# A change to a kernel

A Trainium2 kernel in Tile. Each change is traced through the code before it is run; then its result is given, and at the end why.

## The reference

~~~python
import numpy as np
def setup_inputs():
    m, k, n = 4096, 4096, 4096
    return {
        "a": np.random.randn(m, k).astype(np.float32),
        "b": np.random.randn(k, n).astype(np.float32),
        "alpha": np.float32(0.01),
    }
def reference(a: np.ndarray, b: np.ndarray, alpha: np.float32) -> np.ndarray:
    x = np.matmul(a, b)
    return np.where(x > 0, x, alpha * x)
import numpy as _np_drawn
_drawn = setup_inputs
def setup_inputs():
    _np_drawn.random.seed(242238721)
    return _drawn()
~~~

## The kernel

This version passes the check below.

~~~python
from contextlib import ExitStack
import concourse.bass as bass
import concourse.tile as tile
from concourse import mybir
from concourse._compat import with_exitstack
from concourse.masks import make_identity
P = 128
DT = mybir.dt.float16
BF16 = mybir.dt.bfloat16
FP32 = mybir.dt.float32
U32 = mybir.dt.uint32
SQUARE = mybir.ActivationFunctionType.Square
I32 = mybir.dt.int32
ADD = mybir.AluOpType.add
SUB = mybir.AluOpType.subtract
MULT = mybir.AluOpType.mult
MAX = mybir.AluOpType.max
MIN = mybir.AluOpType.min
LE = mybir.AluOpType.is_le
GE = mybir.AluOpType.is_ge
X = mybir.AxisListType.X
XY = mybir.AxisListType.XY
KC = 8
KW = KC * P
KU = 4
RUNS = [2, 1]
NT = 512
MT = 4
RM = MT * P
TURNS = [[0], [0, 1], [1, 2, 3], [2, 3]]
CACHED = 2
EVEN = 4.0
GREATEST = 1e7
LEAST = 1.0
@with_exitstack
def kernel_body(
    ctx: ExitStack,
    tc: tile.TileContext,
    a: bass.AP,
    b: bass.AP,
    alpha,
    out: bass.AP,
):
    nc = tc.nc
    M, K = a.shape
    K2, N = b.shape
    assert K == K2 == KU * KW
    alpha = float(alpha)
    G = M // (2 * RM)
    J = N // (2 * NT)
    small_pool = ctx.enter_context(tc.tile_pool(name="small", bufs=1))
    a_pool = ctx.enter_context(tc.tile_pool(name="ablk", bufs=2))
    x_pool = ctx.enter_context(tc.tile_pool(name="x", bufs=3))
    b_pool = ctx.enter_context(tc.tile_pool(name="bblk", bufs=2))
    a16_pool = ctx.enter_context(tc.tile_pool(name="a16", bufs=3))
    c_pool = ctx.enter_context(tc.tile_pool(name="c", bufs=2))
    dram_pool = ctx.enter_context(tc.tile_pool(name="kept", bufs=1, space=bass.MemoryType.DRAM))
    psum_pool = ctx.enter_context(tc.tile_pool(name="psum", bufs=1, space=bass.MemoryType.PSUM))
    ident = small_pool.tile([P, P], DT, name="ident")
    make_identity(nc, ident)
    ctx.enter_context(tc.manual_schedule())
    w = small_pool.tile([P, NT], DT, name="w")
    nc.vector.memset(w, 0.0)
    x = small_pool.tile([P, 8], FP32, name="x")
    nc.vector.memset(x, 0.0)
    b_two = [x_pool.tile([P, KC // 2, 2 * NT], FP32, name="b_in", tag="x") for _ in range(2)]
    b_in = [b_two[c // 4][:, c % 4, :] for c in range(KC)]
    a_in = x_pool.tile([P, MT, KW], FP32, name="a_in", tag="x")
    per = KC // RUNS[0]
    src = b[:per * P, :2 * NT].rearrange("(p c) n -> p c n", p=P)
    half = per * P // 2
    nc.sync.dma_start(a_in[:, 0, :half], a[:P, :half])
    nc.scalar.dma_start(a_in[:, 0, half:2 * half], a[:P, half:2 * half])
    nc.scalar.dma_start(b_in[0][:, :NT], src[:, 0, :NT])
    nc.sync.dma_start(b_in[0][:, NT:], src[:, 0, NT:])
    nc.scalar.activation(x, x, SQUARE)
    wp = psum_pool.tile([P, NT], FP32, name="wp", tag="ps3")
    for _ in range(11):
        nc.tensor.matmul(wp, w[:, :P], w, start=True, stop=True)
    at = {}
    bt = {}
    def new_a(g, h, u):
        if (g, h, u) not in at:
            tag = f"a{h + 1}{u // 2 + 1}"
            at[g, h, u] = a_pool.tile([P, KC // 2, RM, 2], DT, name=tag, tag=tag)
        return at[g, h, u]
    def new_b(j, u, nt):
        if (j, u, nt) not in bt:
            tag = f"b{u // 2 + 1}{nt + 1}"
            bt[j, u, nt] = b_pool.tile([P, KC, NT], DT, name=tag, tag=tag)
        return bt[j, u, nt]
    def load_a(row, k0, kw, tiles, to, dt=DT):
        kc = kw // P
        held = []
        def fetch():
            a16 = a16_pool.tile([P, 4 * tiles, kw // 4], dt, name="a16")
            for q in range(4):
                src = a[row:row + tiles * P, k0 + q * kw // 4:k0 + (q + 1) * kw // 4]
                nc.gpsimd.dma_start(a16[32 * q:32 * q + 32], src.rearrange("(g i) w -> i g w", i=32))
            held.append(a16)
        def turn(t0=0, t1=tiles):
            parts = to(t0, t1)
            n = kc // 2 // len(parts)
            src = (held[0][:, 4 * t0:4 * t1, :].rearrange("p g w -> p (g w)").bitcast(U32)
                   .rearrange("p (g j c) -> p g c j", j=32, c=kc // 2))
            for i, part in enumerate(parts):
                nc.vector.transpose(
                    part.rearrange("p c m e -> p c (m e)").bitcast(U32)
                    .rearrange("p c (g i) -> p g c i", i=32),
                    src[:, :, i * n:(i + 1) * n, :],
                )
        return fetch, turn
    def pieces_a(g, h, u, urgent=False):
        if u >= 2 or g:
            return [whole_half(g, h, mt, u // 2) for mt in range(MT) if u % 2 == 0]
        tiles = 2 * RUNS[u]
        kw = KW // RUNS[u]
        def piece(mt, tiles, r):
            def to(t0, t1):
                rows = slice((mt + t0) * P, (mt + t1) * P)
                return [new_a(g, h, u)[:, r * kw // P // 2:(r + 1) * kw // P // 2, rows, :]]
            row = ((g * 2 + h) * MT + mt) * P
            return load_a(row, u * KW + r * kw, kw, tiles, to)
        pieces = [piece(mt, tiles, r) for mt in range(0, MT, tiles) for r in range(RUNS[u])]
        if urgent:
            pieces[:1] = [piece(mt, 2, 0) for mt in range(0, MT, 2)]
        return pieces
    def whole_half(g, h, mt, half):
        def to(t0, t1):
            rows = slice((mt + t0) * P, (mt + t1) * P)
            return [new_a(g, h, 2 * half + k)[:, :, rows, :] for k in range(2)]
        return load_a(((g * 2 + h) * MT + mt) * P, half * 2 * KW, 2 * KW, 1, to)
    def rows_of(mat, u, c, wide, whole):
        if u >= 2 or whole:
            per = 2 * KC
            k0 = u // 2 * 2 * KW
            c += u % 2 * KC
        else:
            per = KC // RUNS[u]
            k0 = u * KW + c // per * per * P
        return mat[k0:k0 + per * P, :].rearrange("(p c) n -> p c n", p=P)[:, c % per:c % per + wide, :]
    def b_rows(j, u, c, wide, nt=None, whole=False):
        n0 = j * 2 * NT + (nt or 0) * NT
        return rows_of(b[:, n0:n0 + (2 * NT if nt is None else NT)], u, c, wide, whole)
    def load_b(j, u, c, wide, nt):
        nc.gpsimd.dma_start(new_b(j, u, nt)[:, c:c + wide, :], b_rows(j, u, c, wide, nt))
    def place(g, h, mt, j, nt):
        row = ((g * 2 + h) * MT + mt) * P
        col = (j * 2 + nt) * NT
        return out[row:row + P, col:col + NT]
    def plain(t):
        return t.rearrange("p c m e -> p (c m e)").rearrange("p (c m) -> p c m", c=KC)
    def a_cols(t, c, mt, is_plain=False):
        rows = slice(mt * P, (mt + 1) * P)
        return plain(t)[:, c, rows] if is_plain else t[:, c // 2, rows, c % 2]
    def new_bank(i):
        return psum_pool.tile([P, NT], FP32, name="ps", tag=f"ps{i}")
    stats = small_pool.tile([P, 3, 2, 16], FP32, name="stats")
    nc.gpsimd.memset(stats[:, 0], 0.0)
    nc.gpsimd.memset(stats[:, 1], 3e38)
    nc.gpsimd.memset(stats[:, 2], 0.0)
    class Measure:
        def __init__(self, which, parts, pairs, room=None):
            self.which, self.parts, self.pairs, self.room = which, parts, pairs, room
            self.held = []
        def place(self, n):
            if self.room is not None:
                return self.room[:, n]
            return a16_pool.tile([P, 2048], BF16, name="sq", tag="a16")
        def square(self, n):
            to = self.place(n)
            nc.scalar.activation(to, self.parts[n], SQUARE)
            self.held.append(to)
        def begin(self):
            for n in range(3):
                self.square(n)
        def end(self):
            total, *more = self.held
            nc.vector.tensor_add(total, total, more[0])
            self.square(3)
            nc.vector.tensor_add(total, total, more[1])
            nc.vector.tensor_add(total, total, self.held[3])
            fold(self.which, total, self.place(2), self.pairs)
    class MeasureApart(Measure):
        def load(self):
            self.loaded = [self.fetch(n) for n in range(3)]
        def fetch(self, n):
            to = self.place(n)
            half, nt, jb = self.parts
            nc.gpsimd.dma_start(
                to.bitcast(DT).rearrange("p (c n) -> p c n", n=NT),
                b_rows(jb, 2 * half + n // 2, n % 2 * 4, 4, nt))
            return to
        def square(self, n):
            to = self.loaded[n] if n < 3 else self.fetch(n)
            nc.scalar.activation(to, to.bitcast(DT), SQUARE)
            self.held.append(to)
    def fold(which, total, turned, pairs, weight=1.0):
        n = 1024
        nc.vector.tensor_add(total[:, :n], total[:, :n], total[:, n:2 * n])
        if not pairs:
            n = 512
            nc.vector.tensor_add(total[:, :n], total[:, :n], total[:, n:2 * n])
        nc.vector.transpose(turned[:, :n].bitcast(U32), total[:, :n].bitcast(U32))
        r = small_pool.tile([P, 16], FP32, name="r")
        if pairs:
            nc.vector.tensor_reduce(r, turned[:, :n].rearrange("p (b k) -> p b k", k=64), axis=X, op=ADD)
        else:
            nc.vector.tensor_reduce(
                r.rearrange("p (b e) -> p b e", e=2),
                turned[:, :n].rearrange("p (b k e) -> p b e k", k=32, e=2), axis=X, op=ADD)
        if weight != 1.0:
            nc.vector.tensor_scalar(r, r, weight, None, op0=MULT)
        for n, op in enumerate((MAX, MIN, ADD)):
            nc.vector.tensor_tensor(stats[:, n, which], stats[:, n, which], r, op)
    class MeasureFirst(Measure):
        def end(self):
            for pairs, n in ((False, 0), (True, 2)):
                if n:
                    self.square(3)
                total = self.held[n]
                nc.vector.tensor_add(total, total, self.held[n + 1])
                fold(self.which, total, self.held[n + 1], pairs, 2.0)
    def halves(t):
        t = t.rearrange("p x y -> p (x y)") if len(t.shape) == 3 else t.rearrange("p c m e -> p (c m e)")
        return [t[:, :2048], t[:, 2048:]]
    def mm(ps, h, u, mt, nt, c, first, last):
        nc.tensor.matmul(
            ps, a_cols(at[0, h, u], c, mt, (h, u) == (0, 0)), bt[0, u, nt][:, c, :],
            start=first, stop=last,
        )
    steps = [
        (t // 2, t % 2, u, i == 0, i == len(turn) - 1)
        for t, turn in enumerate(TURNS)
        for i, u in enumerate(turn)
    ]
    fetches = []
    turns = []
    new = []
    seen = {0}
    for i, (_, h, u, _, _) in enumerate(steps):
        made = pieces_a(0, h, u, i == 1) if i else []
        more = []
        if u not in seen:
            more = [lambda u=u, c=c, nt=nt: load_b(0, u, c, 2, nt)
                    for c in range(0, KC, 2) for nt in range(2)]
        seen.add(u)
        new.append(bool(more))
        fetches.append([fetch for fetch, _ in made] + more)
        turns.append([turn for _, turn in made])
    part = {}
    stores = []
    def leaky(t):
        nc.vector.scalar_tensor_tensor(t, t, alpha, t, op0=MULT, op1=MAX if alpha <= 1 else MIN)
    def spill(t, h, mt, banks):
        for nt in range(2):
            kept = part[h][:, mt, nt * NT:(nt + 1) * NT]
            if t == 0:
                if nt:
                    nc.vector.tensor_copy(kept, banks[mt, nt])
                else:
                    nc.scalar.copy(kept, banks[mt, nt])
            else:
                nc.vector.tensor_add(kept, banks[mt, nt], kept)
        if t:
            kept = part[h][:, mt, :]
            leaky(kept)
            row = (h * MT + mt) * P
            if h == 0:
                nc.sync.dma_start(out[row:row + P, :2 * NT], kept)
            else:
                stores.append((out[row:row + P, :2 * NT], kept))
    runs = RUNS[0]
    rw = per * P
    a_rounded = a_pool.tile([P, MT, KW], DT, name="a_rounded", tag="a22")
    order = [("b", 0), ("a", 0, 0, 1), ("a", 1, 0, 1), ("a", 2, 0, 1), ("a", 3, 0, 1)]
    order += [("b", 1), ("b", 2), ("a", 0, 1, 2), ("b", 3), ("a", 2, 1, 1), ("a", 3, 1, 1)]
    order += [("b", c) for c in range(4, KC)]
    for what, i, *more in order:
        if what == "a":
            r, tiles = more
            k = slice(r * rw, (r + 1) * rw)
            src = a[i * P:(i + tiles) * P, k].rearrange("(t p) k -> p t k", p=P)
            if (i, r) != (0, 0):
                nc.sync.dma_start(a_in[:, i:i + tiles, k], src)
        elif i:
            nc.sync.dma_start(b_in[i], b_rows(0, 0, i, 1)[:, 0, :])
    a0 = new_a(0, 0, 0)
    both = []
    def round_a(i, r, tiles):
        k = slice(r * rw, (r + 1) * rw)
        nc.vector.tensor_copy(a_rounded[:, i:i + tiles, k], a_in[:, i:i + tiles, k])
    def turn_a(i, r, tiles):
        k = slice(r * rw, (r + 1) * rw)
        shared = r and tiles == 1
        if shared and i == MT - 1:
            turned = both.pop()
        else:
            tag = "ps7" if r else f"ps{4 + i}"
            turned = psum_pool.tile([P, per, 2 if r else 1, P], DT, name="turned", tag=tag)
        if shared and i < MT - 1:
            both.append(turned)
        cols = a_rounded[:, :, k].rearrange("m t (p c) -> m t c p", c=per)
        for t in range(tiles):
            slot = i - (MT - 2) if shared else t
            for c in range(per):
                nc.tensor.transpose(turned[:, c, slot, :], cols[:, i + t, c, :], ident)
        if both:
            return
        first = MT - 2 if shared else i
        to = plain(a0)[:, r * per:(r + 1) * per, first * P:(i + tiles) * P]
        turned = turned.rearrange("p c t m -> p c (t m)")
        copy = nc.vector.tensor_copy if r else nc.scalar.copy
        copy(to, turned)
    def round_b(i):
        for nt, copy in ((0, nc.scalar.copy), (1, nc.vector.tensor_copy)):
            copy(new_b(0, 0, nt)[:, i, :], b_in[i][:, nt * NT:(nt + 1) * NT])
    there = {"a": [], "b": []}
    waiting = []
    late = []
    banks = {}
    open_bank = {"late": False}
    def mm0(mt, c, nt, stop=False):
        if (mt, nt) == (MT - 1, 1) and not open_bank["late"]:
            late.append(c)
            return
        started = (mt, nt) in banks
        if not started:
            banks[mt, nt] = new_bank(2 * mt + nt)
        mm(banks[mt, nt], 0, 0, mt, nt, c, not started, stop)
    def work(keep=0):
        now = waiting[:len(waiting) - keep]
        del waiting[:len(now)]
        for nt in range(2):
            for mt, c in now:
                mm0(mt, c, nt)
    def ahead(n):
        return next(m for m in range(len(order) - n) if order[n + 1 + m][0] == "b")
    round_a(*order[1][1:])
    for n, (what, i, *more) in enumerate(order):
        if what == "a":
            r, tiles = more
            if n > 1:
                round_a(i, r, tiles)
            turn_a(i, r, tiles)
            work(2 if r and ahead(n) else 0)
            there["a"] += [(i + t, r) for t in range(tiles)]
            waiting += [(i + t, c) for t in range(tiles) for c in there["b"] if c // per == r]
        else:
            round_b(i)
            work()
            there["b"].append(i)
            waiting += [(mt, i) for mt, r in there["a"] if i // per == r]
            if n < len(order) - 1:
                work(2 if ahead(n) else 1)
        if (what, i) == ("b", 3):
            nc.gpsimd.tensor_copy(x[:, :1], new_b(0, 0, 0)[:, 3, :1])
        if (what, i) == ("a", MT - 1) and more[0]:
            open_bank["late"] = True
            for c in late:
                mm0(MT - 1, c, 1)
    room = x_pool.tile([P, 4, KC // 2 * RM], BF16, name="room", tag="x")
    part[0] = x_pool.tile([P, MT, 2 * NT], FP32, name="part", tag="x")
    for fetch in fetches[1]:
        fetch()
    for nt in range(2):
        for mt, c in waiting:
            mm0(mt, c, nt, stop=c == KC - 1)
    turns[1][0](0, 1)
    for mt in range(MT):
        spill(0, 0, mt, banks)
        if mt == 0:
            turns[1][0](1, 2)
    turns[1][1]()
    turns[1][2]()
    for fetch in fetches[2]:
        fetch()
    for i in range(1, len(steps)):
        t, h, u, first, last = steps[i]
        head = 0 if not new[i] else KC // 2 if last else KC
        groups = [([(mt, c) for c in range(head) for mt in range(MT)], None)]
        if i == 1:
            head = KC // RUNS[u]
            groups = [([(mt, c) for mt in range(MT) for c in range(head)], None)]
        groups += [([(mt, c) for c in range(head, KC)], mt if last else None) for mt in range(MT)]
        following = turns[i + 1] if i + 1 < len(steps) else []
        where = [0, 3] if len(following) < 4 else range(4)
        if i > 1 and i + 1 < len(steps):
            for fetch in fetches[i + 1]:
                fetch()
        if i == 5:
            for u, nt in ((u, nt) for u in range(2) for nt in range(2)):
                for c in range(0, KC, 4):
                    load_b(1, u, c, 4, nt)
        t, h, u, first, last = steps[i]
        if first:
            banks = {(mt, nt): new_bank(2 * mt + nt) for mt in range(MT) for nt in range(2)}
            if h not in part:
                part[h] = x_pool.tile([P, MT, 2 * NT], FP32, name="part", tag="x")
        for g, (todo, leaves) in enumerate(groups):
            for mt, c in todo:
                for nt in range(2):
                    mm(banks[mt, nt], h, u, mt, nt, c, first and c == 0, last and c == KC - 1)
            for piece, turn in enumerate(following):
                if where[piece] == g:
                    turn()
            if leaves is not None:
                spill(t, h, leaves, banks)
        if i == 5:
            first_measure = Measure(0, halves(at[0, 1, 0]) + halves(at[0, 1, 1]), True, room)
            first_measure.begin()
        if i == 6:
            first_measure.end()
    kept = dram_pool.tile([2, KU * KW, NT], DT, name="kept")
    regions = [(0, j) for j in range(1, J)]
    regions += [(g, j) for g in range(1, G) for j in ([2, 0, 3, 1] if g == 2 else [2, 0, 1, 3])]
    def fetch_b(i, quads):
        if i >= len(regions):
            return
        for half, nt in quads:
            for u in (2 * half, 2 * half + 1):
                fetch_unit(i, u, nt)
    def fetch_unit(i, u, nt):
        g, j = regions[i]
        half = u // 2
        t = b_pool.tile([P, KC, NT], DT, name="b", tag=f"b{half + 1}{nt + 1}")
        have_b[i, u, nt] = t
        if g and j == CACHED:
            nc.sync.dma_start(t, rows_of(kept[nt], u, 0, KC, True))
        else:
            for c in range(0, KC, 4):
                nc.gpsimd.dma_start(t[:, c:c + 4, :], b_rows(j, u, c, 4, nt, g > 0))
            if j == CACHED:
                wide = KC // (RUNS + [1, 1])[u]
                for c in range(0, KC, wide):
                    nc.sync.dma_start(rows_of(kept[nt], u, c, wide, False), t[:, c:c + wide, :])
    have_b = {(0, u, nt): bt[1, u, nt] for u in range(2) for nt in range(2)}
    s = {}
    first_a = at[0, 0, 0]
    def flat(t):
        if t is first_a:
            return plain(t).rearrange("p (c e) m -> p c m e", e=2)
        return t.rearrange("p c m e -> p (c m e)")
    def like(t, other):
        return t if other is first_a else t.rearrange("p c m e -> p (c m e)")
    def a_sum(to, x0, x1, op):
        if x0 is first_a or x1 is first_a:
            f = lambda t: flat(t) if t is first_a else t
        else:
            f = flat
        nc.vector.tensor_tensor(f(to), f(x0), f(x1), op)
    def new_s(g, name):
        t = x_pool.tile([P, 2, KC // 2, RM, 2], DT, name=name, tag="x")
        for k in range(2):
            s[g, name, k] = t[:, k]
        return t
    def sum_a(g, name):
        blk = lambda h, half, k: at[g, h, 2 * half + k]
        if name != "s3" and (g, name, 0) not in s:
            new_s(g, name)
        for k in range(2):
            if name == "s1":
                a_sum(s[g, "s1", k], blk(1, 0, k), blk(1, 1, k), ADD)
            elif name == "s2":
                a_sum(s[g, "s2", k], s[g, "s1", k], blk(0, 0, k), SUB)
            elif name == "s3":
                s[g, "s3", k] = blk(1, 0, k)
                a_sum(s[g, "s3", k], blk(0, 0, k), blk(1, 0, k), SUB)
            else:
                a_sum(s[g, "s4", k], blk(0, 1, k), s[g, "s2", k], SUB)
    def operand(g, name, k):
        if name[0] == "s":
            return s[g, name, k]
        return at[g, int(name[1]) - 1, 2 * (int(name[2]) - 1) + k]
    def b_sum(to, x0, x1, op):
        f = lambda t: t.rearrange("p c n -> p (c n)")
        nc.vector.tensor_tensor(f(to), f(x0), f(x1), op)
    def measure(i, which, x, y, jb=None, room=None):
        if jb is not None:
            return MeasureApart(which, (x, y, jb), False)
        if which:
            tiles = [have_b[i, 2 * x + k, y] for k in range(2)]
        else:
            tiles = [at[regions[i][0], x, 2 * y + k] for k in range(2)]
        parts = halves(tiles[0]) + halves(tiles[1])
        if tiles[0] is first_a:
            return MeasureFirst(which, parts, None)
        return Measure(which, parts, not which, room)
    def judge():
        ends = small_pool.tile([P, 3, 2], FP32, name="ends")
        for n, op in enumerate((MAX, MIN, ADD)):
            nc.vector.tensor_reduce(ends[:, n], stats[:, n], axis=X, op=op)
        lines = dram_pool.tile([P, 6], FP32, name="lines")
        nc.sync.dma_start(lines, ends.rearrange("p n w -> p (n w)"))
        line = a16_pool.tile([1, P * 6], FP32, name="line", tag="a16")
        nc.sync.dma_start(line, lines.rearrange("p k -> (p k)").rearrange("(o k) -> o k", o=1))
        by = line.rearrange("o (p n w) -> o n w p", n=3, w=2)
        most, least, total, ok, more = (
            small_pool.tile([1, 2], FP32, name=name) for name in ("most", "least", "total", "ok", "more"))
        for t, n, op in ((most, 0, MAX), (least, 1, MIN), (total, 2, ADD)):
            nc.vector.tensor_reduce(t, by[:, n], axis=X, op=op)
        nc.vector.tensor_scalar(more, least, EVEN, None, op0=MULT)
        nc.vector.tensor_tensor(ok, most, more, LE)
        for t, limit, op in ((most, GREATEST, LE), (least, LEAST, GE), (total, 1e30, LE)):
            nc.vector.tensor_scalar(more, t, limit, None, op0=op)
            nc.vector.tensor_tensor(ok, ok, more, MULT)
        good = small_pool.tile([1, 1], I32, name="good")
        nc.vector.tensor_tensor(good, ok[:, :1], ok[:, 1:], MULT)
        return good
    A11, A12, A22 = (0, 0, 0), (0, 0, 1), (0, 1, 1)
    B11, B12, B21, B22 = ((1, half, nt) for half in range(2) for nt in range(2))
    MEASURED = {
        (0, 1): (None, [A11], B12, B11), (0, 2): (B21, [B22, A22], B12, A12),
        (1, 2): (None, [A11], None, None), (1, 0): (B21, [B22, A12], None, None),
        (1, 1): (B21, [B22, A22], None, None),
        (2, 2): (None, [A11], None, None), (2, 0): (A12, [B11 + (0,)], None, None),
        (2, 3): (B21, [B22, A22], None, None),
        (3, 2): (None, [A11], None, None), (3, 0): (A12, [A22], None, None),
        (3, 1): (B12 + (0,), [B11 + (1,)], None, None), (3, 3): (B12 + (1,), [B11 + (3,)], None, None),
    }
    PRODUCTS = [("a11", 0, 0), ("a12", 1, 0), ("s2", 0, 0), ("s3", 0, 1), ("s1", 0, 0), ("a22", 1, 0), ("s4", 1, 1)]
    HALF = NT // 2
    kept_s = dram_pool.tile([4, P, KC * HALF], DT, name="kept_s")
    side = 0
    def quarter_a(t):
        return t.rearrange("p (c m e) -> p c m e", m=HALF, e=2)
    def rooms(i):
        two = [b_pool.tile([P, 2, KC * HALF], DT, name="q", tag="b12") for _ in range(2)]
        three = [a16_pool.tile([P, KC * HALF], DT, name="sq4", tag="a16") for _ in range(3)]
        tq = {2: two[0][:, 0], 1: two[0][:, 1], 4: two[1][:, 0]}
        sq = {1: three[0], 2: three[1], 3: three[2], 4: two[1][:, 1]}
        return tq, sq
    def quarters_b(i):
        return {(k, n): have_b[i, 2 + k, 1][:, :, n * HALF:(n + 1) * HALF] for k in range(2) for n in range(2)}
    def quarters_s4(g):
        return {(h, k): s[g, "s4", k][:, :, h * HALF:(h + 1) * HALF, :] for h in range(2) for k in range(2)}
    def sums_b(i, tq):
        y = quarters_b(i)
        f = lambda n: tq[n].rearrange("p (c n) -> p c n", n=HALF)
        tt = nc.vector.tensor_tensor
        tt(y[0, 1], y[1, 1], y[0, 1], SUB)
        tt(f(2), y[0, 1], y[0, 0], ADD)
        tt(f(1), y[1, 1], f(2), SUB)
        tt(f(4), y[1, 0], f(2), SUB)
    def sums_s4(g, sq):
        x = {key: q.rearrange("p c m e -> p c (m e)") for key, q in quarters_s4(g).items()}
        f = lambda n: sq[n].rearrange("p (c m) -> p c m", m=2 * HALF)
        tt = nc.vector.tensor_tensor
        tt(f(1), x[1, 0], x[1, 1], ADD)
        tt(f(2), f(1), x[0, 0], SUB)
        tt(f(3), x[0, 0], x[1, 0], SUB)
        tt(f(4), x[0, 1], f(2), SUB)
        for n in range(4):
            nc.sync.dma_start(kept_s[n], sq[n + 1])
    def next_a(g, h, half):
        made = [p for k in range(2) for p in pieces_a(g, h, 2 * half + k)]
        return made
    for i, (g, j) in enumerate(regions):
        final = i == len(regions) - 1
        turning = i + 1 < len(regions) and regions[i + 1][0] != g
        B = lambda half, nt, k: have_b[i, 2 * half + k, nt]
        ybank = 0 if i % 2 == 0 else 4
        zbank = 4 - ybank
        def product(n, banks, first):
            name, half, nt = PRODUCTS[n]
            todo = [(k, c) for k in range(2) for c in range(KC)]
            order = [(mt, k, c) for k, c in todo for mt in range(MT)]
            if final and n == 6:
                order = [(mt, k, c) for mt in range(MT) for k, c in todo]
            for mt, k, c in order:
                t = operand(g, name, k)
                nc.tensor.matmul(
                    banks[mt], a_cols(t, c, mt, t is first_a), B(half, nt, k)[:, c, :],
                    start=first and (k, c) == (0, 0), stop=(k, c) == (1, KC - 1), skip_group_check=not first,
                )
        def new_c(side):
            pairs = [c_pool.tile([P, 2, NT], FP32, name="c", tag=f"c{side}") for _ in range(2)]
            return pairs, [pairs[mt // 2][:, mt % 2, :] for mt in range(MT)]
        def keep(banks, side):
            _, kept = new_c(side)
            for mt in range(MT):
                nc.scalar.copy(kept[mt], banks[mt])
            return kept
        def quarters_product(i, y, acc, other, tq, sq):
            pairs, kept = new_c(side)
            block = lambda r, n: pairs[r][:, :, n * HALF:(n + 1) * HALF]
            b = quarters_b(i)
            x = quarters_s4(g)
            f = lambda n: tq[n].rearrange("p (c n) -> p c n", n=HALF)
            into = lambda bank: [bank[:, m * HALF:(m + 1) * HALF] for m in range(2)]
            onto = lambda r, n: [y[2 * r + m][:, n * HALF:(n + 1) * HALF] for m in range(2)]
            pair = lambda bank: bank.rearrange("p (m n) -> p m n", m=2)
            def part(xq, yq, to, first=False):
                for c in range(KC):
                    for m in range(2):
                        rows = slice(m * P, (m + 1) * P)
                        nc.tensor.matmul(
                            to[m], xq[:, c // 2, rows, c % 2], yq[:, c, :],
                            start=first and (c, m) == (0, 0), stop=c == KC - 1, skip_group_check=True,
                        )
            part(x[0, 1], b[1, 0], onto(0, 0))
            part(x[0, 0], b[0, 0], into(acc), True)
            nc.scalar.copy(block(0, 0), pair(acc))
            part(quarter_a(sq[4]), b[1, 1], onto(0, 1))
            part(quarter_a(sq[2]), f(2), into(acc))
            nc.scalar.copy(block(0, 1), pair(acc))
            part(quarter_a(sq[1]), f(1), into(other), True)
            nc.vector.tensor_add(block(0, 1), pair(other), block(0, 1))
            part(quarter_a(sq[3]), b[0, 1], into(acc))
            for n in (1, 0):
                nc.scalar.copy(block(1, n), pair(acc))
            nc.vector.tensor_add(block(1, 1), pair(other), block(1, 1))
            part(x[1, 1], f(4), onto(1, 0))
            for mt in range(MT):
                nc.vector.tensor_add(kept[mt], y[mt], kept[mt])
            return kept
        def add(acc, banks):
            for mt in range(MT):
                nc.vector.tensor_add(acc[mt], banks[mt], acc[mt])
        def leave(acc, h, nt):
            for mt in range(MT):
                leaky(acc[mt])
                nc.sync.dma_start(place(g, h, mt, j, nt), acc[mt])
        if i == 0:
            for u, nt in ((2, 0), (2, 1), (3, 0), (3, 1)):
                fetch_unit(0, u, nt)
            for to, kept_part in stores:
                nc.gpsimd.dma_start(to, kept_part)
            sum_a(g, "s1")
            sum_a(g, "s2")
        coming = {}
        if turning:
            for h in range(2):
                for half in range(2):
                    coming[h, half] = next_a(g + 1, h, half)
        def fetch_a(h, half, some=slice(None)):
            if turning:
                for fetch, turn in coming[h, half][some]:
                    fetch()
                    turn()
        y = [new_bank(ybank + mt) for mt in range(MT)]
        z = [new_bank(zbank + mt) for mt in range(MT)]
        middle, late_ones, fifth, sixth = MEASURED.get((g, j), (None, [], None, None))
        middle = middle and measure(i, *middle)
        late_ones = [measure(i, *x) for x in late_ones]
        first_of_group = i == 0 or regions[i - 1][0] != g
        in_quarters = g > 0 and not turning and not final
        a_later = turning and g > 0
        middle_apart = isinstance(middle, MeasureApart)
        if middle_apart:
            middle.load()
        product(0, y, True)
        if middle and not middle_apart:
            middle.begin()
        u1 = keep(y, side)
        if middle_apart:
            middle.begin()
        for k in range(2):
            b_sum(B(0, 1, k), B(1, 1, k), B(0, 1, k), SUB)
            b_sum(B(0, 0, k), B(0, 1, k), B(0, 0, k), ADD)
        if middle and not middle_apart:
            middle.end()
        if not a_later:
            fetch_a(0, 0)
        product(1, z, True)
        add(u1, z)
        if first_of_group:
            sum_a(g, "s3")
        leave(u1, 0, 0)
        for k in range(2):
            b_sum(B(1, 0, k), B(1, 0, k), B(0, 0, k), SUB)
        if middle_apart:
            middle.end()
        apart = late_ones and isinstance(late_ones[0], MeasureApart)
        if apart:
            late_ones[0].load()
        fetch_a(0, 0 if a_later else 1)
        product(2, y, False)
        if late_ones:
            late_ones[0].begin()
        u2 = keep(y, 1 - side)
        for k in range(2):
            b_sum(B(0, 0, k), B(1, 1, k), B(0, 0, k), SUB)
        if first_of_group:
            sum_a(g, "s4")
        if late_ones and not apart:
            late_ones[0].end()
        if a_later:
            fetch_a(0, 1)
        z = [new_bank(zbank + mt) for mt in range(MT)]
        product(3, z, True)
        v = keep(z, side)
        if not in_quarters:
            fetch_b(i + 1, [(0, 1)])
        fetch_a(1, 0)
        if apart:
            late_ones[0].end()
        for m in late_ones[1:]:
            m.begin()
            m.end()
        if in_quarters:
            tq, sq = rooms(i)
            if first_of_group:
                sums_s4(g, sq)
                sums_b(i, tq)
        product(4, y, False)
        a21 = None
        if turning:
            new_s(g + 1, "s1")
            t = new_s(g + 1, "s2").rearrange("p k c m e -> p (k c m e)").bitcast(BF16)
            a21 = measure(i + 1, 0, 1, 0, None, t.rearrange("p (n w) -> p n w", n=4))
            a21.begin()
        add(v, y)
        leave(v, 1, 1)
        if in_quarters and not first_of_group:
            for n in (4, 2, 1, 3):
                nc.sync.dma_start(sq[n], kept_s[n - 1])
            sums_b(i, tq)
        if a21:
            a21.end()
        if fifth:
            fifth = measure(i + 1, *fifth)
            fifth.begin()
            fifth.end()
        fetch_b(i + 1, [(0, 0)])
        if final:
            good = judge()
        product(5, z, False)
        fetch_b(i + 1, [(1, 0)])
        add(u2, z)
        fetch_a(1, 1, slice(3))
        leave(u2, 1, 0)
        if sixth:
            sixth = measure(i + sixth[0], *sixth)
            sixth.begin()
            sixth.end()
        fetch_a(1, 1, slice(3, None))
        if turning:
            for name in ("s1", "s2"):
                sum_a(g + 1, name)
        if in_quarters:
            kept_c = quarters_product(i, y, new_bank(zbank + 2), new_bank(zbank + 3), tq, sq)
            for u, nt in ((3, 1), (0, 1), (2, 1), (1, 1)):
                fetch_unit(i + 1, u, nt)
            leave(kept_c, 0, 1)
        else:
            product(6, y, False)
            fetch_b(i + 1, [(1, 1)])
            if final:
                even = nc.values_load(good[0:1, 0:1], min_val=0, max_val=1)
            _, kept_c = new_c(side)
            for mt in range(MT):
                nc.scalar.copy(kept_c[mt], y[mt])
                leaky(kept_c[mt])
                nc.sync.dma_start(place(g, 0, mt, j, 1), kept_c[mt])
        side = 1 - side
    with tc.If(even == 0):
        for m in range(M // RM):
            a_blocks = []
            for u in range(KU):
                t = a_pool.tile([P, KC // 2, RM, 2], BF16, name="a", tag=f"a{u // 2 + 1}{m % 2 + 1}")
                for mt in range(0, MT, 2):
                    to = lambda t0, t1: [t[:, :, (mt + t0) * P:(mt + t1) * P, :]]
                    fetch, turn = load_a((m * MT + mt) * P, u * KW, KW, 2, to, BF16)
                    fetch()
                    turn()
                a_blocks.append(t)
            for n in range(N // NT):
                banks = [new_bank(n % 2 * 4 + mt) for mt in range(MT)]
                cols = slice(n * NT, (n + 1) * NT)
                for u in range(KU):
                    t = b_pool.tile([P, KC, NT], BF16, name="b", tag=f"b{u // 2 + 1}{n % 2 + 1}")
                    src = b[u * KW:(u + 1) * KW, cols].rearrange("(p c) n -> p c n", p=P)
                    nc.gpsimd.dma_start(t, src)
                    for c in range(KC):
                        for mt in range(MT):
                            nc.tensor.matmul(
                                banks[mt], a_cols(a_blocks[u], c, mt), t[:, c, :],
                                start=(u, c) == (0, 0), stop=(u, c) == (KU - 1, KC - 1),
                            )
                for mt in range(MT):
                    t = c_pool.tile([P, 2, NT], FP32, name="c", tag=f"c{mt % 2}")[:, 0]
                    nc.scalar.copy(t, banks[mt])
                    leaky(t)
                    nc.sync.dma_start(out[(m * MT + mt) * P:(m * MT + mt + 1) * P, cols], t)
_INS = ['a', 'b', 'alpha']
_OUTS = [((4096, 4096), 'float32')]
_NUMBERS = {'alpha': 0.009999999776482582}
def kernel(**inputs):
    import numpy as _np
    import concourse.bacc as _bacc
    import concourse.tile as _tile
    from concourse import mybir as _mybir
    from concourse.bass_utils import run_bass_kernel_spmd as _run
    nc = _bacc.Bacc("TRN2", target_bir_lowering=False, num_devices=1)
    arrays, args = {}, []
    for name in _INS:
        if name in _NUMBERS:
            args.append(_NUMBERS[name])
            continue
        a = _np.ascontiguousarray(inputs[name])
        if a.dtype.kind in "iu":
            a = a.astype(_np.int64)
        arrays[f"in_{name}_dram"] = a
        args.append(nc.dram_tensor(f"in_{name}_dram", a.shape, _mybir.dt.from_np(a.dtype), kind="ExternalInput").ap())
    for i, (shape, dtype) in enumerate(_OUTS):
        dt = _mybir.dt.from_np(_np.dtype(dtype))
        args.append(nc.dram_tensor(f"out_{i}_dram", shape, dt, kind="ExternalOutput").ap())
    with _tile.TileContext(nc) as tc:
        kernel_body(tc, *args)
    r = _run(nc, [arrays], core_ids=[0])
    got = tuple(r.results[0][f"out_{i}_dram"] for i in range(len(_OUTS)))
    return got[0]
~~~

## The check

Each version is built for the chip and then run in the instruction-level simulator with its race detector on. The run must end, and the outputs must be finite and agree with the reference within bounds. A version can fail by a data race, a semaphore race, a deadlock, NaN or inf, wrong values, a read of memory that it has not written, or a refusal by the build. The simulator fills memory that was never written with NaN and refuses most reads of bytes that still belong to an earlier tile. Tile gives a tile its slot at its first write; tiles of one tag take their slots in the order in which the code first writes them, while other ready work may be reordered; a deadlock over slots is found when the kernel is built. The race detector takes semaphore waits and drains, with what follows from them, as order. Queue order serves between TensorE's matmuls and transposes, except in the row-tile case below; on another engine it does not order a compute instruction's write after an earlier compute instruction's read, whatever the distance. It also counts as data races, when nothing orders them, two engines on one PSUM bank and 32-partition quadrant, reads included; two matmuls from different row tiles of one tiling mode into one bank and quadrant; and two Pool instructions in which different Q7 cores both read or both write the same 16 partitions, the cores being counted from each operand's start partition. A wait on an engine's compute instruction covers its earlier compute instructions. Most reads of SBUF or PSUM bytes last written under another tensor's name are refused, padding included.

## Change 1, to the kernel above

~~~diff
--- before.py
+++ after.py
@@ -513,13 +513,15 @@
         (0, 1): (None, [A11], B12, B11), (0, 2): (B21, [B22, A22], B12, A12),
         (1, 2): (None, [A11], None, None), (1, 0): (B21, [B22, A12], None, None),
         (1, 1): (B21, [B22, A22], None, None),
-        (2, 2): (None, [A11], None, None), (2, 0): (A12, [B11 + (0,)], None, None),
+        (2, 2): (None, [A11], None, None), (2, 0): (A12, [], None, None),
         (2, 3): (B21, [B22, A22], None, None),
         (3, 2): (None, [A11], None, None), (3, 0): (A12, [A22], None, None),
-        (3, 1): (B12 + (0,), [B11 + (1,)], None, None), (3, 3): (B12 + (1,), [B11 + (3,)], None, None),
+        (3, 1): (B12 + (0,), [], None, None), (3, 3): (B12 + (1,), [], None, None),
     }
+    EARLY = [(2, 0), (2, 3), (3, 1)]
     PRODUCTS = [("a11", 0, 0), ("a12", 1, 0), ("s2", 0, 0), ("s3", 0, 1), ("s1", 0, 0), ("a22", 1, 0), ("s4", 1, 1)]
     HALF = NT // 2
+    b_late = False
     kept_s = dram_pool.tile([4, P, KC * HALF], DT, name="kept_s")
     side = 0
     def quarter_a(t):
@@ -563,7 +565,8 @@
         zbank = 4 - ybank
         def product(n, banks, first):
             name, half, nt = PRODUCTS[n]
-            todo = [(k, c) for k in range(2) for c in range(KC)]
+            order_k = ks if name in ("s2", "s1") else (0, 1)
+            todo = [(k, c) for k in order_k for c in range(KC)]
             order = [(mt, k, c) for k, c in todo for mt in range(MT)]
             if final and n == 6:
                 order = [(mt, k, c) for mt in range(MT) for k, c in todo]
@@ -571,7 +574,7 @@
                 t = operand(g, name, k)
                 nc.tensor.matmul(
                     banks[mt], a_cols(t, c, mt, t is first_a), B(half, nt, k)[:, c, :],
-                    start=first and (k, c) == (0, 0), stop=(k, c) == (1, KC - 1), skip_group_check=not first,
+                    start=first and (k, c) == todo[0], stop=(k, c) == todo[-1], skip_group_check=not first,
                 )
         def new_c(side):
             pairs = [c_pool.tile([P, 2, NT], FP32, name="c", tag=f"c{side}") for _ in range(2)]
@@ -647,21 +650,28 @@
         in_quarters = g > 0 and not turning and not final
         a_later = turning and g > 0
         middle_apart = isinstance(middle, MeasureApart)
-        if middle_apart:
-            middle.load()
+        early = measure(i, *B11) if (g, j) in EARLY else None
+        if early:
+            early.begin()
+        ks = (1, 0) if b_late else (0, 1)
+        b_late = in_quarters
         product(0, y, True)
         if middle and not middle_apart:
             middle.begin()
         u1 = keep(y, side)
+        if early:
+            early.end()
         if middle_apart:
-            middle.begin()
-        for k in range(2):
+            middle.load()
+        for k in ks:
             b_sum(B(0, 1, k), B(1, 1, k), B(0, 1, k), SUB)
             b_sum(B(0, 0, k), B(0, 1, k), B(0, 0, k), ADD)
         if middle and not middle_apart:
             middle.end()
         if not a_later:
             fetch_a(0, 0)
+        if middle_apart:
+            middle.begin()
         product(1, z, True)
         add(u1, z)
         if first_of_group:
@@ -679,7 +689,7 @@
         if late_ones:
             late_ones[0].begin()
         u2 = keep(y, 1 - side)
-        for k in range(2):
+        for k in ks:
             b_sum(B(0, 0, k), B(1, 1, k), B(0, 0, k), SUB)
         if first_of_group:
             sum_a(g, "s4")
@@ -740,7 +750,7 @@
                 sum_a(g + 1, name)
         if in_quarters:
             kept_c = quarters_product(i, y, new_bank(zbank + 2), new_bank(zbank + 3), tq, sq)
-            for u, nt in ((3, 1), (0, 1), (2, 1), (1, 1)):
+            for u, nt in ((3, 1), (1, 1), (2, 1), (0, 1)):
                 fetch_unit(i + 1, u, nt)
             leave(kept_c, 0, 1)
         else:
@@ -749,12 +759,17 @@
             if final:
                 even = nc.values_load(good[0:1, 0:1], min_val=0, max_val=1)
             _, kept_c = new_c(side)
+            def store(mt):
+                nc.sync.dma_start(place(g, 0, mt, j, 1), kept_c[mt])
             for mt in range(MT):
                 nc.scalar.copy(kept_c[mt], y[mt])
                 leaky(kept_c[mt])
-                nc.sync.dma_start(place(g, 0, mt, j, 1), kept_c[mt])
+                if not (final and mt == MT - 1):
+                    store(mt)
         side = 1 - side
-    with tc.If(even == 0):
+    with tc.If(even == 1) as inputs:
+        store(MT - 1)
+    with inputs.Else():
         for m in range(M // RM):
             a_blocks = []
             for u in range(KU):
@@ -779,7 +794,7 @@
                                 start=(u, c) == (0, 0), stop=(u, c) == (KU - 1, KC - 1),
                             )
                 for mt in range(MT):
-                    t = c_pool.tile([P, 2, NT], FP32, name="c", tag=f"c{mt % 2}")[:, 0]
+                    t = c_pool.tile([P, 2, NT], FP32, name="c", tag=f"c{side}")[:, 0]
                     nc.scalar.copy(t, banks[mt])
                     leaky(t)
                     nc.sync.dma_start(out[(m * MT + mt) * P:(m * MT + mt + 1) * P, cols], t)
~~~

### Trace

1. The diff, hunk by hunk.
- `MEASURED` loses its late entry at (2,0), (3,1) and (3,3). New `EARLY = [(2, 0), (2, 3), (3, 1)]`, `b_late = False`.
- `product` takes its `k` order from `ks` for "s2" and "s1"; `start`/`stop` use `todo[0]`, `todo[-1]` (PSUM banks `y`).
- Region head: `early.begin()` before `product(0, ...)`, `early.end()` after `keep`. `middle.load()` moves behind it and the apart `middle.begin()` moves behind the sums (tag `a16`). The `b_sum` loops run over `ks`.
- The quarter path fetches (3,1), (1,1), (2,1), (0,1) (tags b22, b12).
- The last store moves into `tc.If(even == 1)`; the fallback becomes the `Else`, with its `c` tiles under `c{side}`.

2. Coverage of the B11 measures. The removed ones were j=0 at (2,0), j=1 at (3,1), j=3 at (3,3). The new ones run at regions with j=0, 3, 1. `measure(i, *B11)` is `measure(i, 1, 0, 0)`, so it squares `have_b[i, 0, 0]` and `have_b[i, 1, 0]`. The sum that overwrites B(0,0,k) comes after `early.end()`, so the raw values are read. All measures precede `judge()` in (3,3).

3. `ks` and the accumulation flags. Does a reversed order lose a start? `first=True` goes only to products 0, 1 and 3 ("a11", "a12", "s3"), which use order (0, 1), so their start stays at (0, 0). "s2" and "s1" pass `first=False`; they add into `y`, whose bits product 0 set on every column. The Trainium skill's PSUM page says a matmul without `first_mm` adds where the bit is set. Sums over k commute up to rounding. `ks` is assigned before every call of `product`. Closed.

4. The fetch order in the quarter path. Tag b12 has two slots, held by the two `q` tiles of `rooms`; the new unit 1 then unit 0 take them as the quarter parts finish. Tag b22 still gets u=3, then u=2. `have_b` is keyed by u, so each reader gets its own tile. `in_quarters` requires g > 0, so the writes of `kept` in (0,2) are not affected. Closed.

5. The tail. There are 3 + 3·4 = 15 regions; `side` starts at 0 and flips 15 times, so it is 1 at the fallback. The last `kept_c` used side 0, tag c0. Its second pair is still read by `store(MT - 1)` in the If. The Else takes c1, whose last tiles, `u2`, were stored before. `store` closes over the final `g`, `j` and `kept_c`. On even == 1 the missing rows are written; otherwise the Else writes all of `out`. Closed.

6. Slots of tag a16: `a16_pool` has `bufs=3`, and `Measure.place` without a room makes a tile with `tag="a16"`. How many are alive at (2,0)? `early.begin()` squares three tiles, e0, e1, e2: all three slots. `MEASURED[2, 0]` gives middle A12 = (0, 0, 1), no `jb`, no room, and `at[2, 0, 2]` is not `first_a`, so it is a plain `Measure`. `middle_apart` is False, so `middle.begin()` runs directly after `product(0, ...)` and before `early.end()`: m0, m1, m2 are first written before e3. At (2,3), middle B21 behaves likewise. Only (3,1), with the apart B12+(0,), was moved behind `early.end()`.

7. ScalarE order by hand at (2,0): e0, e1, e2, m0, m1, m2, four copies of `keep`, e3. VectorE order: e-add1 (reads e1), e-add2 (reads e2), e-add3 (reads e3), the folds of early, the b sums, then `middle.end()`.
- e-add1 frees e1's slot; m0 takes it.
- e-add2 needs only e0 and e2, so it runs and frees e2's slot; m1 takes it.
- m2 needs a third slot. e0 is `total` and lives until early's `fold` has turned it. That needs e-add3, which needs e3. e3 stands behind m2 on ScalarE, and behind m2 in the first-write order of the tag.
- m0 and m1 are freed only in `middle.end()`, which on VectorE stands behind e-add3.
So m2 waits for e-add3 or `middle.end()`, both of which wait behind e3, and e3 waits behind m2. This is a closed cycle in code order.

8. Could reordering open it? If VectorE ran the first add of `middle.end()` ahead of e-add3, m1 would come free, m2 could be written, the second middle add would free a slot for e3, and the chain would drain. The body, however, enters `tc.manual_schedule()` before this code, which by its name keeps each engine's order as written; what exactly it keeps is not printed. An earlier pattern in the passing code needs checking: for u=2 four `whole_half` fetches are issued ahead of their turns with three slots. There, GpSimd's fourth fetch merely waits for VectorE's first turn, which depends on no later fetch, so engine order suffices. It shows a wait on later code across engines is allowed, not that one engine's instructions are swapped.

9. Did the kernel before the change have two measures open at once in a16? `late_ones[0]` begins after `middle.end()`, `fifth` and `sixth` each begin and end together, and `a21` and `first_measure` have their own room. Each roomless measure reuses its own freed slots. The overlap of two three-tile measures is new.

10. The remaining place, (3,1): early e0 to e2, then `early.end()`, then `middle.load()` with three a16 tiles, squared in `middle.begin()` before product 1. The loads wait for early's slots, which need nothing from the loads. Closed.

11. Weighing. Values, PSUM flags, tail and fetch order hold. The fault met first is the a16 slot cycle at region (2,0), repeated at (2,3). It is certain if each engine keeps its written order and avoidable only if VectorE's adds are moved across measures. The forecast is a slot deadlock found by the build; the doubt left is how far `manual_schedule` permits reordering.

Verdict before the run: it deadlocks (chance of passing: 27 in 100).

### Result

The version deadlocked.

~~~text
DeadlockException: Deadlock detected!
Tile b_6783 (needed by I-6784, InstDMACopy from kernel.py::432) is waiting for a slot of tag 'b11' of pool 'bblk' (bufs=2); all of that tag's slots are held by b_6115, b_6118.
Tile sq_6431 (needed by I-6432, InstActivation from kernel.py::172) is waiting for a slot of tag 'a16' of pool 'a16' (bufs=3); all of that tag's slots are held by sq_6357, sq_6427, sq_6429.
If the tiles on a line above must be live at the same time, raise bufs= for their tag or give some of them another tag.
  line 824, in kernel: with _tile.TileContext(nc) as tc:
~~~

## Trying a fix

Steps 6 and 7 found this cycle. On the `a16` line, `sq_6357` matches e0 and `sq_6427`, `sq_6429` match m0, m1, numbered past the 64 matmuls of `product(0, y, True)`; `sq_6431` is m2. The `b11` line is a later load, likely stalled behind it. The repair must put `middle.begin()` behind `early.end()`.

~~~diff
--- before.py
+++ after.py
@@ -657,9 +657,9 @@
         b_late = in_quarters
         product(0, y, True)
-        if middle and not middle_apart:
-            middle.begin()
         u1 = keep(y, side)
         if early:
             early.end()
+        if middle and not middle_apart:
+            middle.begin()
         if middle_apart:
             middle.load()
~~~

With the patch e3 and the `turned` tile of `early` are first written before m0, so the three slots of `a16` drain through VectorE's adds and `fold`. That cures (2, 0) and (2, 3) alike. A plain middle measure still reads its operand before any sum overwrites it, and its three tiles are alone until `middle.end()`. The remaining risk is a second fault in the apart measures or in the `If` and `Else` tail, both unreached so far. Chance of passing: 84 in 100.

The patched version passed the check.

The run confirms the cure: with `early.end()` ahead of `middle.begin()` the build finds an order, and the `If` and `Else` tail builds too; the patched version was not run on a chip. No hunk was tested alone. The patch also puts the plain middle squares behind the four copies of `keep(y, side)` at regions outside `EARLY`, such as (1,0) and (3,0), where the cycle did not exist. The check asked for no other mending. The sentence before the patch that the repair "must" move `middle.begin()` is too strict: as the message says, more slots for `a16`, or another tag for the tiles of one of the two measures, could also break the cycle where SBUF has the room.

## Why change 1 failed

First writes of one tag keep code order, so a tile that would let a held slot go must not be first written behind the tile that waits for that slot, unless another slot of the tag comes free first. Here none does: e0 needs e3, and the instructions of `middle.end()` that would free m0 and m1 stand behind e-add3 on VectorE. The rule comes from the check's text; the three slots come from `bufs=3` in the code. Before the change, each measure without its own `room` had ended before the next one began, so no two shared tag `a16` while open.

On a chip. The build stops while the instructions are being ordered, so no program exists and nothing reaches a chip.

The trace in hindsight. Step 7 decided it, with the slots and the order of calls from step 6. Step 8 left open whether VectorE's adds could be moved across measures under `tc.manual_schedule()`, resting on the name; the result settles that they were not moved so as to open the cycle. The repeat at (2,3) in step 11 follows from the same lines, but the build stopped once, so it is not separately shown; the patched version orders both regions alike and passes. The trace did not foresee the `b11` line.

To carry over. When a change opens one multi-tile measurement before another on the same tag has closed, count the slots still held and check whether the tile that would release them is first written behind the waiting one.
